# A change to a kernel

A Trainium2 kernel in Tile. Each change is traced through the code before it is run; then its result is given, and at the end why.

## The inputs

From the reference program:

~~~python
D_MODEL = 1024
BATCH = 1
SEQ = 1024
DEPTH = 2
N_MIXERS = 2
N_ATTN_LAYERS = (DEPTH + 1) // 2
N_POOL_LAYERS = DEPTH // 2
N_HEADS = 8
HEAD_DIM = D_MODEL // (2 * N_HEADS)
V_DIM = 2 * HEAD_DIM
QK_WIDTH = 2 * N_HEADS * HEAD_DIM
ROT_DIM = HEAD_DIM // 4
ROPE_THETA = 500000.0
Q_BLOCK = 128
SUBLN_EPS = 1e-5
POOL_WINDOWS = (2, 4, 8, 16)
N_POOL_GROUPS = len(POOL_WINDOWS)
POOL_GROUP_DIM = D_MODEL // N_POOL_GROUPS
N_GROUPS = 4
EXPERTS_PER_GROUP = 8
N_EXPERTS = N_GROUPS * EXPERTS_PER_GROUP
TOP_K = 2
D_EXPERT = D_MODEL // 2
MOE_BLOCK = 128
ROUTER_BIAS_SCALE = 0.01
DEEPNORM_ALPHA = (2 * DEPTH) ** 0.25
DEEPNORM_BETA = (8 * DEPTH) ** -0.25
LN_EPS = 1e-5
CHUNK = 64
EPS = 1e-6
ROPE_THETA_2 = 10000.0
RET_HEADS = 4
RET_HEAD_DIM = 64
RET_WIDTH = RET_HEADS * RET_HEAD_DIM
MLA_HEADS = 8
MLA_NOPE = 64
MLA_ROPE = 32
MLA_V = 64
MLA_WIDTH = MLA_HEADS * MLA_V
MLA_Q_RANK = 256
MLA_KV_RANK = 128
GLA_HEADS = 4
GLA_DK = 32
GLA_DV = 64
GLA_KWIDTH = GLA_HEADS * GLA_DK
def setup_inputs(seed=0):
    out = dict(first_inputs(seed))
    for name, value in second_inputs(seed + 1).items():
        if name != "x":
            out[name + "_2"] = value
    return out
def setup_inputs(seed=0):
    import zlib
    import numpy as np
    out = dict(_drawn_inputs(seed))
    spreads = {}
    factors = {'attn_lk1': 3.566,
     'attn_lq2': 4.2,
     'attn_sub_g': 4.379,
     'pool_scale': 6.112,
     'moe_b_grp_router': 6.973,
     'moe_b_exp_router': 5.045,
     'norm_w_2': 6.9,
     'ada_b_2': 2.87,
     'mla_q_norm_2': 8.0,
     'w_uq_2': 2.723,
     'mla_kv_norm_2': 8.0,
     'gla_b_g2_2': 8.0,
     'gla_norm_2': 8.0,
     'final_norm_2': 2.874}
    for name, (base, spread) in spreads.items():
        noise = np.random.default_rng([zlib.crc32(name.encode()), seed]).standard_normal(out[name].shape)
        drawn = base * np.exp(spread * noise) if base else spread * noise
        out[name] = jnp.asarray(drawn.astype(out[name].dtype))
    for name, factor in factors.items():
        out[name] = (out[name] * factor).astype(out[name].dtype)
    return out
~~~

## The kernel

This version passes the check below. Parts that the changes do not touch are left out, as marked.

~~~python
import math
from contextlib import ExitStack
import numpy as np
import concourse.bass as bass
import concourse.tile as tile
from concourse import mybir
from concourse.bass import ds
F32 = mybir.dt.float32
F32R = mybir.dt.float32r
BF16 = mybir.dt.bfloat16
I32 = mybir.dt.int32
AF = mybir.ActivationFunctionType
# ... lines 13 to 15 left out
S = 1024
D = 1024
P = 128
NT = S // P
KD = D // P
NH = 8
def host_consts():
    c = {}
    f = np.float32
    c["ident"] = np.eye(P, dtype=f)
# ... lines 26 to 53 left out
    same = ch[:, None] == ch[None, :]
    c["gmask"] = np.stack([(i[None, :] >= i[:, None]) & same, (i[None, :] < i[:, None]) & same], 1).astype(f)
    c["qmask"] = np.where(ch[None, :] > ch[:, None], f(-2.0 ** 100), f(0)).astype(f)
    return c
class Ctx:
    def __init__(self, tc, a):
        self.tc, self.nc, self.a = tc, tc.nc, a
        self.n = 0
    def name(self, s):
        self.n += 1
        return f"{s}_{self.n}"
    def split(self, src, hi, lo, lo_eng=None):
        self.nc.scalar.activation(hi, src, AF.Copy)
        (lo_eng or self.nc.vector).tensor_tensor(lo, src, hi.bitcast(F32), op=ALU.subtract)
    def mm3(self, out, wh, wl, xh, xl, start, stop):
        mm = self.nc.tensor.matmul
# ... lines 70 to 88 stand in the diff
        hi, lo = w[:, 0], w[:, 1]
        for j in range(0, a, a // steps):
            k = slice(j, j + a // steps)
            self.split(raw[:, k], hi[:, k], lo[:, k], lo_eng)
        return hi, lo
    def rsqrt(self, pool, v, shape):
# ... lines 95 to 120 stand in the diff
        return w[:, 0], w[:, 1]
def phase_qkv(g, x_in, v_sb, fill):
    tc, nc, a = g.tc, g.nc, g.a
    w_qkv = a["attn_w_qkv"][0]
    qd, kd = a["qd"], a["kd"]
    with tc.tile_pool(name="p1", bufs=1) as p1, tc.tile_pool(name="p1w", bufs=2) as pw, \
         tc.tile_pool(name="p1ps", bufs=2, space=PSUM) as ps:
        xh = p1.tile([P, KD, S], F32R, name="xh")
        xl = p1.tile([P, KD, S], F32R, name="xl")
        piece = lambda c0: g.load_raw(w_qkv[:, c0:c0 + 256].rearrange("(k p) c -> p k c", p=P), pw, "wraw")
        for t in range(NT):
            if t == 2:
# ... lines 133 to 139 stand in the diff
            for wi, dst in ((0, qd), (1, kd)):
                c0 = wi * D + b * 256
                raw, first = piece(c0) if first is None else first, None
                wh = pw.tile([P, 2, KD, P], F32R, tag="whi", name=g.name("whi"))
                wl = pw.tile([P, 2, KD, P], F32R, tag="wlo", name=g.name("wlo"))
                rv = raw.rearrange("p k (hm j d) -> p j k hm d", hm=4, d=8)
                for j in range(4):
                    g.split(rv[:, j], wh[:, 0].rearrange("p k (j hm d) -> p j k hm d", j=4, d=8)[:, j],
                            wl[:, 0].rearrange("p k (j hm d) -> p j k hm d", j=4, d=8)[:, j])
                g.split(raw.rearrange("p k (hm d) -> p k hm d", hm=4)[:, :, :, 32:64],
                        wh[:, 1].rearrange("p k (hm d) -> p k hm d", hm=4), wl[:, 1].rearrange("p k (hm d) -> p k hm d", hm=4))
                fhl = [[pw.tile([P, S], F32R, tag=tag, name=g.name(tag)) for tag in ("fh", "fl")] for m in range(2)]
                for half in range(2):
                    for m, (fh, fl) in enumerate(fhl):
                        acc = ps.tile([P, 512], F32, tag="acc", name=g.name("acc"), bufs=4)
                        sl = slice(half * 512, half * 512 + 512)
                        for k in range(KD):
                            g.mm3(acc, wh[:, m, k], wl[:, m, k], xh[:, k, sl], xl[:, k, sl], k == 0, k == KD - 1)
# ... lines 158 to 167 left out
                        if wi == 0:
                            nc.scalar.activation(fh[:, sl], f, AF.Copy, scale=0.125)
                            nc.vector.scalar_tensor_tensor(fl[:, sl], f, 0.125, fh[:, sl].bitcast(F32), op0=ALU.mult, op1=ALU.subtract)
                        else:
                            g.split(f, fh[:, sl], fl[:, sl])
                for m, (fh, fl) in enumerate(fhl):
                    for part, src in ((0, fh), (1, fl)):
                        d4 = dst[4 * b:4 * b + 4, part]
                        if m == 0:
                            for j in range(4):
                                nc.sync.dma_start(d4[:, j * 8:j * 8 + 8, :], src[j * 32:j * 32 + 32].bitcast(F32))
                        else:
                            nc.sync.dma_start(d4[:, 32:64, :], src.bitcast(F32))
                fill(3 * b + wi, pw, ps)
            c0 = 2 * D + b * 256
            raw = piece(c0)
            wh, wl = (pw.tile([P, KD, 256], F32R, tag=tag, name=g.name(tag)) for tag in ("whi", "wlo"))
            g.split(raw, wh, wl)
            for t in range(NT):
                acc = ps.tile([P, 512], F32, tag="acc", name=g.name("acc"), bufs=4)
                for k in range(KD):
                    g.mm3(acc[:, :256], xh[:, k, t * P:t * P + P], xl[:, k, t * P:t * P + P], wh[:, k], wl[:, k], k == 0, k == KD - 1)
                nc.scalar.activation(v_sb[b][:, t], acc[:, :256], AF.Copy)
            fill(3 * b + 2, pw, ps)
class Attention:
# ... lines 193 to 196 left out
    def lambdas(self, pc):
# ... lines 198 to 202 left out
        for j, nm in enumerate(("attn_lq1", "attn_lk1", "attn_lq2", "attn_lk2")):
# ... lines 204 to 217 left out
        nc.vector.tensor_copy(self.idb, g.ident)
# ... lines 219 to 223 left out
    def load(self, h):
        g, nc, a = self.g, self.g.nc, self.g.a
        qk = self.qk[h] = []
        for m in range(2):
            r = 2 * h + m
            q, kh, kl = (self.pk[h % 2].tile([P, S], F32R, tag=f"{n}{m}", name=g.name(n)) for n in ("q", "kh", "kl"))
            nc.sync.dma_start(q.bitcast(F32), a["qd"][r].rearrange("s d t -> (s d) t"))
            for half in range(2):
                nc.sync.dma_start(kh[64 * half:64 * half + 64].bitcast(F32), a["kd"][r, 0])
                nc.sync.dma_start(kl[64 * half:64 * half + 64].bitcast(F32), a["kd"][r, 1])
            qk.append((q, kh, kl))
    def tile(self):
        return self.PS.tile([P, S], F32, tag="S", name=self.g.name("S"), bufs=3)
    def scores(self, h, i):
# ... lines 238 to 246 left out
        else:
            s_m = [self.tile() for _ in range(2)]
# ... lines 249 to 264 left out
        for m in range(2):
            p = pp.tile([P, 512 if small else S], F32, tag=f"p{m}{sz}", name=g.name("p"), bufs=2 if m else 3)
            nc.scalar.activation(p[:, :n], s_m[m][:, :n], AF.Exp, bias=mx[:, m:m + 1], accum_out=sm[m])
            p_m.append(p)
# ... lines 269 to 275 left out
    def turn(self, p, i):
        g, nc = self.g, self.g.nc
        pT = []
        for j0 in range(0, i + 1, 4):
            n = min(4, i + 1 - j0)
            s = self.half()
            for j in range(n):
                nc.tensor.transpose(s[:, j * P:j * P + P], p[:, (j0 + j) * P:(j0 + j) * P + P], g.ident)
# ... lines 284 to 288 left out
            pT.append(x)
# ... lines 290 to 299 left out
    def norm(self, h):
# ... lines 301 to 314 left out
        G.tensor_tensor(r0, self.s0.pop(h), g.mone, op=ALU.pow)
# ... lines 316 to 321 left out
    def norm_last(self, k):
        g, nc, pp, B = self.g, self.g.nc, self.pp, self.g.nc.vector
        h, two = NH - 1, slice(k, NT - k, NT - 1 - 2 * k)
# ... lines 325 to 334 left out
        tp = self.half().rearrange("p (k d) -> p k d", d=P)
        for j in range(2):
            nc.tensor.transpose(tp[:, j], o[:, j], g.ident)
        nc.scalar.activation(self.oT[:, h].rearrange("p (k d) -> p k d", d=P)[:, two], tp[:, 0:2], AF.Copy, scale=self.sub_g)
    def turn_out(self, h):
        nc, o = self.g.nc, self.oraw.pop(h)
        tp = self.tile()
        for k in range(NT):
            nc.tensor.transpose(tp[:, k * P:k * P + P], o[:, k], self.g.ident)
        nc.scalar.activation(self.oT[:, h], tp, AF.Copy, scale=self.sub_g)
    def run(self, oT, fill):
        g, tc = self.g, self.g.tc
        self.oT = oT
        with tc.tile_pool(name="p2k", bufs=1) as pk, tc.tile_pool(name="p2c", bufs=1) as pc, tc.tile_pool(name="p2p", bufs=2) as self.pp, \
             tc.tile_pool(name="p2ps", bufs=4, space=PSUM) as self.PS:
            self.pk.append(pk)
# ... lines 351 to 354 left out
            for n in range(4 * NH + 2):
                for kind, step, lag in order:
# ... lines 357 to 361 left out
                    if step == 0:
                        if kind == "long" and k == 0:
                            if h + 1 < NH:
                                self.load(h + 1)
# ... lines 366 to 371 left out
                    else:
                        self.out(st.pop((kind, u)), h, i)
# ... lines 374 to 386 left out
def layer_norm(g, pool, z, dst, gb, eps=1e-5):
# ... lines 388 to 397 left out
    for c in range(2):
        sl = slice(c * 512, c * 512 + 512)
# ... lines 400 to 409 left out
    rs = g.rsqrt(pool, v, [P, 1])
    sh = pool.tile([P, 1], F32, tag="ln_sh", name=g.name("sh"))
    nc.vector.scalar_tensor_tensor(sh, mv[:, 0:1], -1.0, rs, op0=ALU.mult, op1=ALU.mult)
    return rs, sh
def norm_apply(g, z, stats, gb):
    nc = g.nc
    rs, sh = stats
    nc.scalar.activation(z, z, AF.Identity, scale=rs, bias=sh)
    nc.vector.tensor_mul(z, z, gb[:, 0])
    nc.gpsimd.tensor_tensor(z, z, gb[:, 1], op=ALU.add)
def load_gb(g, pool, tag, layer, n):
    gb = pool.tile([P, 2, D], F32, tag=tag, name=g.name("gb"))
    for j, a in enumerate((g.a["ln_g"], g.a["ln_b"])):
# ... lines 423 to 428 stand in the diff
        self.wr = pool.tile([P, KD, 36], F32, tag="wr", name=g.name("wr"))
        nc.sync.dma_start(self.wr[:, :, 0:4], a["moe_w_grp_router"][layer].rearrange("(k p) c -> p k c", p=P))
        nc.sync.dma_start(self.wr[:, :, 4:36], a["moe_w_exp_router"][layer].rearrange("(k p) c -> p k c", p=P))
        self.br = pool.tile([P, 36], F32, tag="br", name=g.name("br"))
        nc.sync.dma_start(self.br[:, 0:4], a["moe_b_grp_router"][layer:layer + 1].broadcast_to([P, 4]))
# ... lines 434 to 455 stand in the diff
        hv = self.h[t].rearrange("p (k d) -> p k d", d=P)
        for q in range(2):
            tp = ps.tile([P, 4, P], F32, tag="tp", name=g.name("tp"))
            for k in range(4):
                nc.tensor.transpose(tp[:, k], hv[:, 4 * q + k], g.ident)
            nc.scalar.activation(hT[:, 4 * q:4 * q + 4], tp, AF.Copy)
        nc.scalar.dma_start(self.hd[t * P:(t + 1) * P], self.h[t])
        return hT
    def logits(self, t, hT, ps):
        g, nc = self.g, self.g.nc
        lp = ps.tile([P, 512], F32, tag="tp", name=g.name("lp"))
        for k in range(KD):
            nc.tensor.matmul(lp[:, :36], hT[:, k], self.wr[:, k], start=k == 0, stop=k == KD - 1)
# ... lines 469 to 472 left out
    def temp(self, pool, lead, T, trail, n, dt=F32):
        lead, trail = tuple(lead), tuple(trail)
        x = pool.tile([P, math.prod(lead + (4,) + trail)], dt, tag="t_" + n, name=self.g.name(n))
        shape = lead + (T,) + trail
        names = [f"d{j}" for j in range(len(shape))]
        return x[:, 0:math.prod(shape)].rearrange(f"p ({' '.join(names)}) -> p {' '.join(names)}", **dict(zip(names, shape)))
    def onehot(self, pool, src, n, tab, tag):
        g, nc, T = self.g, self.g.nc, src.shape[1]
        mx = self.temp(pool, (), T, (), tag + "mx")
        nc.vector.tensor_reduce(mx, src, axis=AX.X, op=ALU.max)
        oh = self.temp(pool, (), T, (n,), tag + "oh")
        nc.vector.tensor_tensor(oh, src, mx[:, :, None].broadcast_to([P, T, n]), op=ALU.is_equal)
# ... lines 485 to 489 left out
    def route(self, t0, t1, pool, ps):
        g, nc = self.g, self.g.nc
        T, B = t1 - t0, nc.vector
        ts = slice(t0, t1)
        lg = self.lg[:, ts]
        if t0 == 0:
# ... lines 496 to 500 left out
            self.sg = pool.tile([P, 2, 32], F32, name=g.name("sg"))
            self.sums(ps, "tb", bufs=2)
        t_ = lambda a, b, n, dt=F32: self.temp(pool, a, T, b, n, dt)
        bc = lambda ap, shape: ap.broadcast_to(shape)
# ... lines 505 to 519 left out
        for s in range(1, t1):
            lo = max(s, t0)
            nc.tensor.matmul(pos[:, lo - t0:T], g.ones_bf, self.M[:, lo - s:t1 - s], start=False, stop=s == t1 - 1)
# ... lines 523 to 526 left out
        if t1 == NT:
            self.slots()
# ... lines 529 to 558 left out
    def windows(self, pool, t0, t1):
        g, B, T, ts = self.g, self.g.nc.vector, t1 - t0, slice(t0, t1)
        Bm = self.temp(pool, (2,), T, (3, 32), "Bm")
        for k in range(2):
            shape = [P, T, 2, 32]
            B.tensor_tensor(Bm[:, k, :, 0:2], self.OH[:, k, ts, None, :].broadcast_to(shape),
                            g.tcode[:, k, ts, :, None].broadcast_to(shape), op=ALU.mult)
        A = self.temp(pool, (2,), T, (P,), "A")
        shape = [P, 2, T, P]
        B.tensor_tensor(A, g.iota[:, None, None, :].broadcast_to(shape), self.pos[:, :, ts, None].broadcast_to(shape), op=ALU.is_equal)
# ... lines 569 to 576 left out
        for k in range(2):
            for t in range(t0, t1):
                self.g.nc.tensor.matmul(out, A[:, k, t - t0], Bm[:, k, t - t0], start=k + t == 0, stop=k == 1 and t == NT - 1)
    def slots(self):
        self.g.nc.vector.tensor_scalar(self.idx, self.tb, 2.0 * S, None, op0=ALU.add)
    def slot_gates(self):
        B = self.g.nc.vector
        B.tensor_copy(self.sg[:, 0], self.tg[:, 0])
        B.tensor_scalar(self.sg[:, 1], self.tb[:, 1], -1.0 * S, ALPHA, op0=ALU.is_lt, op1=ALU.mult)
    def gather(self, xg, idx):
        self.g.nc.gpsimd.indirect_dma_start(out=xg, out_offset=None, in_=self.hd,
            in_offset=bass.IndirectOffsetOnAxis(ap=idx, axis=0), bounds_check=S - 1, oob_is_err=False)
    def x_t(self, xg, pool, ps):
# ... lines 590 to 596 stand in the diff
        acc = [ps.tile([P, 512], F32, tag=f"acc{j}", name=g.name("gu")) for j in range(2)]
        for kb in range(2):
            if kb == 1 and between is not None:
                between()
            for j, w in enumerate((wg, wu)):
# ... lines 602 to 608 stand in the diff
        sg = pool.tile([P, 512], F32, tag="sgu", name=g.name("sgu"))
        nc.scalar.activation(sg, acc[0], AF.Silu)
        nc.vector.tensor_mul(sg, sg, acc[1])
        return sg
    def turn_mid(self, sg, pool, ps):
        g, nc = self.g, self.g.nc
# ... lines 615 to 638 stand in the diff
                                          bounds_check=2 * S - 1, oob_is_err=False)
        if no_dep is not None:
            for o in no_dep:
                g.tc.declare_no_dep(st.ins, o.ins, reason="other rows")
            no_dep.append(st)
    def run(self, xgs, ahead):
        g, nc, tc, a, l = self.g, self.g.nc, self.g.tc, self.g.a, self.l
        wg, wu, wd = a["moe_w_gate"][l], a["moe_w_up"][l], a["moe_w_down"][l]
        near = dict(reuse_waits="tile")
        with tc.tile_pool(name=g.name("moe"), bufs=2, **near) as pool, tc.tile_pool(name=g.name("moeps"), bufs=2, space=PSUM, **near) as ps:
            for x in xgs:
                nc.gpsimd.memset(x, 0.0)
            no_dep = []
            buf = lambda e: xgs[e % 4]
            down = lambda e, mid: self.down(None, mid, buf(e), self.sg[:, :, e:e + 1], self.idx[:, 1, e:e + 1], pool, ps, no_dep)
            gather = lambda e: self.gather(buf(e), self.idx[:, 0, e:e + 1])
            for e in range(3):
# ... lines 656 to 667 stand in the diff
                    gather(e + 3)
                sg = nsg
            down(31, self.turn_mid(sg, pool, ps))
        spare = ahead()
        with tc.tile_pool(name=g.name("more"), bufs=1, **near) as pool, tc.tile_pool(name=g.name("moreps"), bufs=1, space=PSUM, **near) as ps:
            self.wp = OnePiece(g, *spare)
            nr = nc.values_load(self.nround[0:1, 0:1], min_val=0, max_val=7, skip_runtime_bounds_check_because="a count of comparisons")
            with tc.For_i(0, nr, 1):
                xg = pool.tile([P, D], F32, tag="xg", name=g.name("xg"))
                nc.gpsimd.memset(xg, 0.0)
                nc.vector.tensor_scalar(self.pos, self.pos, -float(P), None, op0=ALU.add)
                self.sums(ps, "tb", bufs=2)
                for t0 in (0, 4):
                    self.gates(self.windows(self.rt, t0, t0 + 4), t0, t0 + 4)
                self.slots()
                self.slot_gates()
                with tc.For_i(0, 32, 1) as e:
# ... lines 685 to 687 left out
                    nc.vector.tensor_copy(gc, self.sg[:, :, ds(e, 1)])
                    self.gather(xg, ic[:, 0])
                    x = self.x_t(xg, pool, ps)
                    one = lambda w: w[ds(e, 1)].rearrange("o r c -> (o r) c")
                    sg = self.gate_up(one(wg), one(wu), x, pool, ps)
                    self.down(one(wd), self.turn_mid(sg, pool, ps), xg, gc, ic[:, 1], pool, ps, None)
# ... lines 694 to 698 left out
def consts(g, pool, tmp):
    nc, a = g.nc, g.a
    g.ident = pool.tile([P, P], F32, name="ident")
    nc.sync.dma_start(g.ident, a["ident"])
# ... lines 703 to 720 left out
def proj_piece(w, j):
    n, kb = divmod(j, 2)
    return w[kb * 512:kb * 512 + 512, n * 512:n * 512 + 512].rearrange("(k p) c -> p k c", p=P)
def proj_ln(g, W, act, order, late, h, gb, moe, released, fill=None, first=None):
# ... lines 725 to 727 left out
    with tc.tile_pool(name=g.name("pl"), **near) as pool, tc.tile_pool(name=g.name("plps"), space=PSUM, **near) as ps:
        def cut(t):
            if t == 0 and first is not None:
                ah, al = first[:, 0], first[:, 1]
            else:
                ah, al = (pool.tile([P, KD, P], F32R, tag=tag, name=g.name(tag)) for tag in ("ah", "al"))
            n = KD // len(act)
            for ks in firsts if t == 0 else (order,):
                for j in range(len(act)):
                    k = [x for x in ks if x // n == j]
                    if k:
                        k0, k1 = min(k), max(k) + 1
                        with tc.high_priority(100) if t == 0 and first is not None else ExitStack():
                            g.split(act[j][:, k0 - j * n:k1 - j * n, t * P:t * P + P], ah[:, k0:k1], al[:, k0:k1])
            return ah, al
        def mm(acc, a, n, ks):
            for k in ks:
                wh, wl = W[2 * n + k // 4]
                g.mm3(acc, a[0][:, k], a[1][:, k], wh[:, k % 4], wl[:, k % 4], k == order[0], k == order[-1])
        a = cut(0)
        for t in range(NT):
            z = h[t]
            acc = [ps.tile([P, 512], F32, tag=f"acc{n}", name=g.name("acc"), bufs=1) for n in range(2)]
            nxt = cut(t + 1) if t + 1 < NT else None
# ... lines 752 to 767 left out
            a = nxt
            if fill is not None:
                fill(t, pool)
        moe.logits(NT - 1, moe.turn(NT - 1, ps, pool), ps)
def t_gemm(g, wh, wl, col, xh, xl, acc, nk=KD):
    for k in range(nk):
        g.mm3(acc, wh[:, k, col:col + P], wl[:, k, col:col + P], xh[:, k], xl[:, k], k == 0, k == nk - 1)
class Pooling:
    order = (3, 2, 1, 0)
    def __init__(self, g, wp, H, R):
        self.g, self.wp, self.H, self.R = g, wp, H, R
    def load(self, gi, tag):
        a = self.g.a
        return self.g.load_raw(a["pool_w_grp"][0].rearrange("g (c p) d -> p (g c) d", p=P) if gi is None else
                            a["pool_w_in"][0][:, gi * 256:gi * 256 + 256].rearrange("(k p) c -> p k c", p=P), self.R, tag)
    def start(self):
        self.ws = [self.wp.split(self.load(gi, tag)) for gi, tag in zip(self.order, ("r4", "r5"))]
# ... lines 785 to 788 left out
        acc = ps.tile([P, 512], F32, tag="acc", name=g.name("acc"))
# ... lines 790 to 805 left out
    def group(self, gi, ps):
        g, nc = self.g, self.g.nc
        ph, pl = (self.R.tile([P, 2, S], F32R, tag=tag, name=g.name("ph")) for tag in ("r6", "r7"))
        for m in range(2):
            g.split(self.chunk(gi, m), ph[:, m], pl[:, m])
        gh, gl = (x[:, 2 * gi:2 * gi + 2] for x in self.wg)
        for m in range(2):
            for half in range(2):
                acc = ps.tile([P, 512], F32, tag="acc", name=g.name("acc"))
                sl = slice(half * 512, half * 512 + 512)
                t_gemm(g, gh, gl, m * P, ph[:, :, sl], pl[:, :, sl], acc, 2)
                nc.scalar.activation(self.chunk(gi, m)[:, sl], acc, AF.Copy, scale=self.ls[:, 2 * gi + m:2 * gi + m + 1])
    def run(self, x, pool, ps, last_load, after):
        g, nc, a = self.g, self.g.nc, self.g.a
        with g.tc.issue_after(last_load):
            raws = [self.load(self.order[2], "r7"), self.load(None, "r5")]
        self.mavg = pool.tile([P, 4, 16], F32, name="mavg")
        nc.sync.dma_start(self.mavg, a["mavg"])
        self.ls = pool.tile([P, KD], F32, name="ls")
        nc.sync.dma_start(self.ls, a["pool_scale"].rearrange("o (k p) -> p (o k)", p=P))
        self.y = [self.H.tile([P, 4, S], F32, tag="wcut", name=g.name("yT")) for _ in range(2)]
        jm = [(j, m) for j in range(2) for m in range(2)]
        acc = [ps.tile([P, 512], F32, tag="acc", name=g.name("acc")) for _ in jm]
        for part in range(2):
            sl = slice(part * 256, part * 256 + 256)
            for (j, m), c in zip(jm, acc):
                t_gemm(g, *self.ws[j], m * P, *(y[:, :, sl] for y in x[0]), c[:, sl])
        for (j, m), c in zip(jm, acc):
# ... lines 834 to 837 left out
        w, self.wg = (self.wp.split(raw) for raw in raws)
        raw = self.load(self.order[3], "r4")
        for j in (2, 3):
# ... lines 841 to 844 left out
            if j == 2:
                w = self.wp.split(raw)
# ... lines 847 to 851 left out
def mod_rows(g, layer, blk, pool, buf, state):
    nc, a = g.nc, g.a
    if "c" not in state:
        c = pool.tile([P, KD], F32, tag="c", name="c_raw", bufs=1)
        nc.sync.dma_start(c, a["c_2"].rearrange("o (k p) -> p (o k)", p=P))
        ce = pool.tile([P, KD], F32, tag="ce", name="c_exp", bufs=1)
        nc.scalar.activation(ce, c, AF.Exp, scale=-1.0)
# ... lines 859 to 865 left out
    sl = slice(blk * 512, blk * 512 + 512)
    s = pool.tile([P, 512], F32, tag="adas", name=g.name("adas"))
    for kb in range(4):
        w = buf().rearrange("p (k c) -> p k c", k=2)
        nc.sync.dma_start(w, a["ada_w_2"][layer, kb * 256:kb * 256 + 256, sl].rearrange("(k p) c -> p k c", p=P))
        for k in range(2):
            ck = c[:, 2 * kb + k:2 * kb + k + 1]
            if kb + k == 0:
# ... lines 874 to 877 left out
def mod_store(g, md, pool, ps, state):
# ... lines 879 to 881 left out
    layer, sl, s = state.pop("sum")
    acc = ps.tile([P, 512], F32, tag="tp", name=g.name("mod"))
# ... lines 884 to 888 left out
def rope_tables(g, pool, rd, part):
# ... lines 890 to 894 left out
    sl = slice(part * n, part * n + n)
# ... lines 896 to 899 left out
    for j in range(2):
# ... lines 901 to 910 left out
        nc.scalar.activation(cs[:, 0], an, AF.Sin, scale=0.5)
# ... lines 912 to 916 left out
class Second:
# ... lines 918 to 922 left out
    def h(self, shape, dtype=F32):
        return self.H.tile(shape, dtype, tag="wcut", name=self.g.name("h"))
    def r(self, j, shape, dtype=F32):
        return self.R.tile(shape, dtype, tag=f"r{j}", name=self.g.name("r"))
    def load_mod(self, l, pool, tag, tmp, ttag):
        g, nc = self.g, self.g.nc
        self.mod = pool.tile([P, 2, D], F32, tag=tag, name=g.name("mod"))
        nw = tmp.tile([P, D], F32, tag=ttag, name=g.name("nw"))
        nc.sync.dma_start(self.mod[:, 0], self.md[l:l + 1, D:2 * D].broadcast_to([P, D]))
        nc.sync.dma_start(self.mod[:, 1], self.md[l:l + 1, 0:D].broadcast_to([P, D]))
        nc.sync.dma_start(nw, g.a["norm_w_2"][l:l + 1].broadcast_to([P, D]))
        nc.vector.scalar_tensor_tensor(self.mod[:, 0], self.mod[:, 0], 1.0, nw, op0=ALU.add, op1=ALU.mult)
    def start_layer(self):
        self.x2 = [[self.h([P, KD, 512], F32R) for part in range(2)] for half in range(2)]
# ... lines 937 to 949 left out
    def turn_input(self, t, hn, tp=None):
        g, nc = self.g, self.g.nc
        if tp is None:
            tp = self.PS.tile([P, S], F32, tag="tp", name=g.name("tp"))
        tp = tp.rearrange("p (k t) -> p k t", t=P)
# ... lines 955 to 957 left out
    def piece(self, c0, raw=None):
        g, nc = self.g, self.g.nc
        if raw is None:
            raw = self.raw_pool.tile([P, KD, P], F32, tag="wraw", name=g.name("wraw"))
# ... lines 962 to 965 left out
        hi, lo = (self.W.tile([P, KD, P], F32R, tag=tag, name=g.name(tag)) for tag in ("whi", "wlo"))
# ... lines 967 to 973 left out
    def tcol(self, tag="A"):
        wh, wl = self.next_piece()
        acc = self.ps(tag)
# ... lines 977 to 981 left out
    def natural(self, dst):
# ... lines 983 to 985 left out
        tp = self.ps("B").rearrange("p (t c) -> p t c", c=P)
# ... lines 987 to 989 left out
    def first_tiles(self, feed):
        accs = [self.ps("A") for _ in self.first]
# ... lines 992 to 998 left out
    def rope64(self, acc, dst):
# ... lines 1000 to 1002 left out
        for q in range(4):
            src = slice(32 * (q ^ 1), 32 * (q ^ 1) + 32)
# ... lines 1005 to 1016 left out
    def store_mix(self, v, z, chunk, eng=None):
        g, nc = self.g, self.g.nc
        (eng or nc.vector).tensor_tensor(z, v, z, op=ALU.mult)
        hi, lo = self.t4("tb"), self.t4("lo")
# ... lines 1021 to 1099 left out
        nc.scalar.activation(ab, ab, AF.Exp, scale=-1.0)
# ... lines 1101 to 1110 left out
        nc.scalar.activation(en, cum, AF.Exp, scale=-1.0)
# ... lines 1112 to 1170 left out
    def mixers(self, feed):
        g, nc, a, l = self.g, self.g.nc, self.g.a, self.l
        with ExitStack() as es:
# ... lines 1174 to 1177 left out
            accs = self.first_tiles(feed)
# ... lines 1179 to 1273 left out
    def mla(self, late, early):
        g, nc, a, l = self.g, self.g.nc, self.g.a, self.l
        B = nc.vector
        scale = 96.0 ** -0.5
# ... lines 1278 to 1286 left out
        for k in range(2):
            raw = self.uq[:, k]
# ... lines 1289 to 1303 left out
        def rotary(grp):
            f, u, hi = t4("tb"), t4("z"), t4("p")
# ... lines 1306 to 1325 left out
        def heads(pair):
# ... lines 1327 to 1336 left out
            for q in range(2):
                h = 2 * pair + q
                src = acc[64 * q:64 * q + 64]
# ... lines 1340 to 1400 left out
        for n in range(len(todo) + 4):
# ... lines 1402 to 1411 left out
            if n in (42, 52, 58):
                raws = self.load_out((n - 42) // 8, [early.tile([P, 2, 512], F32, tag=f"wq{j}", name=g.name("wo")) for j in range(2)])
                if n < 58:
                    self.split_out(n // 50, raws, nc.gpsimd)
        self.split_out(2, raws, None)
        self.split_out(3, self.load_out(3, [t4("p").rearrange("p (k c) -> p k c", k=2) for _ in range(2)]), None)
    def attend_scores(self, qs, ks, i, sm, pool, late):
# ... lines 1419 to 1422 left out
        q = slice(i * P, i * P + P)
# ... lines 1424 to 1433 left out
        p = late.tile([P, 512], F32, tag="ps", name=g.name("ps"), bufs=2) if small else self.t4("p")
        nc.scalar.activation(p[:, :n], s[:, :n], AF.Exp, bias=mx, accum_out=sm)
        return p
    def attend_sums(self, pair, sums, pool):
        g, nc = self.g, self.g.nc
        nc.vector.reciprocal(sums, sums)
        tp = self.PSs.tile([P, 512], F32, tag="S", name=g.name("rt"))
        nc.tensor.transpose(tp[0:16, 0:P], sums.rearrange("p h t -> p (h t)"), g.ident)
        r = pool.tile([16, P], F32, tag="rt", name=g.name("rt"))
        nc.scalar.activation(r, tp[0:16, 0:P], AF.Copy)
        nc.sync.dma_start(self.rrd[pair].rearrange("h (t c) -> (h t) c", c=P), r)
        rb = self.t4("lo")
# ... lines 1446 to 1448 left out
    def attend_turn(self, p, i, pT):
        g, nc = self.g, self.g.nc
        for j0 in range(0, i + 1, 4):
            j1 = min(j0 + 4, i + 1)
            tp = self.PSt.tile([P, 4, P], F32, tag="T", name=g.name("T"))
            for j in range(j0, j1):
                nc.tensor.transpose(tp[:, j - j0], p[:, j * P:j * P + P], g.ident)
            if i < 4:
                nc.scalar.activation(pT[:, j0:j1], tp[:, 0:j1 - j0], AF.Copy)
            else:
                g.split(tp[:, 0:j1 - j0], pT[:, j0:j1, 0], pT[:, j0:j1, 1])
    def attend_short(self, pT, i, h, vf, u):
# ... lines 1461 to 1465 left out
        r = slice(64 * (h % 2), 64 * (h % 2) + 64)
        nc.scalar.activation(u[0:64, i * P:i * P + P], o[r, 0:P], AF.Copy)
    def attend_out(self, pT, i, h, vv, u):
# ... lines 1469 to 1472 left out
        sl = slice(i * P, i * P + P)
        nc.scalar.activation(u[:, sl], o[:, 0:P], AF.Copy)
        nc.vector.tensor_add(u[:, sl], o[:, P:2 * P], u[:, sl])
    def load_out(self, piece, raws):
        nc, a, l = self.g.nc, self.g.a, self.l
        n, kb = divmod(piece, 2)
        for q in range(2):
            r0 = kb * 512 + q * 256
            nc.sync.dma_start(raws[q], a["w_out_2"][l][r0:r0 + 256, n * 512:n * 512 + 512].rearrange("(k p) c -> p k c", p=P))
        return raws
    def split_out(self, piece, raws, lo_eng):
        if piece == 0:
            self.wo = []
        hi, lo = (self.r(s, [P, 4, 512], F32R) for s in ((6, 7), (0, 3), (4, 5), (1, 2))[piece])
        for q in range(2):
            self.g.split(raws[q], hi[:, 2 * q:2 * q + 2], lo[:, 2 * q:2 * q + 2], lo_eng)
        self.wo.append((hi, lo))
    def load_mix(self, t, pool):
        g, nc = self.g, self.g.nc
        m = pool.tile([P, 2, KD, P], F32R, tag="mx", name=g.name("mx"))
# ... lines 1493 to 1496 left out
    def products(self, acc, m, n, ks):
        for k in ks:
            wh, wl = self.wo[2 * n + k // 4]
            self.g.mm3(acc[:, n * 512:n * 512 + 512], m[:, 0, k], m[:, 1, k], wh[:, k % 4], wl[:, k % 4], k == 0, k == 5)
# ... lines 1501 to 1508 left out
    def first_pieces(self, raws):
        self.first = [self.piece(c0, raw) for c0, raw in zip(self.todo, raws)]
    def layer(self, feed, xres, finish):
# ... lines 1512 to 1517 left out
        if finish is None:
            self.l += 1
            self.weights()
        else:
            self.wes.enter_context(self.pool("ofill", 1, side="right")).tile([P, 4, D], F32, name=g.name("fill"))
        with self.pool("ox", 2) as pool, self.pool("om", 2, side="right") as pm, self.pool("oc", 1) as pc, self.pool("owr", 2) as self.raw_pool, self.pool("oxps", 2, space=PSUM) as self.PS:
            hn = [pool.tile([P, D], F32, tag="hn", name=g.name("hn"))]
            x = pool.tile([P, D], F32, tag="x", name=g.name("x"))
            ms = [self.load_mix(t, pm) for t in range(2)]
            accs = [self.PS.tile([P, S], F32, tag="acc", name=g.name("acc")) for t in range(2)]
            for n in range(2):
                for t in range(2):
                    self.products(accs[t], ms[t], n, (0, 1, 2, 3, 4, 6, 7))
            for t in range(2):
                for n in range(2):
                    self.products(accs[t], ms[t], n, (5,))
            gt = pc.tile([P, D], F32, tag="gt", name=g.name("gt"))
            for t in range(NT):
                if t > 0:
                    hn.append(pool.tile([P, D], F32, tag="hn", name=g.name("hn")))
                    x = pool.tile([P, D], F32, tag="x", name=g.name("x"))
                if t > 1:
                    ms.append(self.load_mix(t, pm))
                    accs.append(self.PS.tile([P, S], F32, tag="acc", name=g.name("acc")))
                    for n in range(2):
                        self.products(accs[t], ms[t], n, (0, 1, 2, 3, 4, 6, 7, 5))
                nc.sync.dma_start(x, xres[t * P:t * P + P])
                if t == 0:
                    nc.sync.dma_start(gt, self.md[l:l + 1, 2 * D:3 * D].broadcast_to([P, D]))
                    if finish is None:
                        self.load_mod(l + 1, pc, "mod", pool, "hn")
                        self.start_layer()
                self.output(t, x, accs[t], gt, hn[t])
                if finish is not None:
# ... lines 1552 to 1560 left out
def b2_consts(g, pool, tmp):
    nc, a = g.nc, g.a
    def load(name, shape):
        t = pool.tile(shape, F32, name="c_" + name)
        nc.sync.dma_start(t, a[name])
        return t
    g.r_dm = load("r_dm", [P, 4, P])
    g.r_kw = load("r_kw", [P, 4])
    g.r_qw = load("r_qw", [P, 2, P])
    g.r_sd = load("r_sd", [P, 2])
    g.bones = load("bones", [P, P])
    g.tri16 = load("tri16", [P, P])
    g.gmask = load("gmask", [P, 2, P])
# ... lines 1574 to 1583 left out
    nc.vector.tensor_copy(g.idb, g.ident)
# ... lines 1585 to 1590 left out
def program(tc, a, out):
    nc = tc.nc
    g = Ctx(tc, a)
    dram = lambda name, shape: nc.dram_tensor(name, shape, F32).ap()
    a["qd"], a["kd"] = dram("qd", (16, 2, 64, S)), dram("kd", (16, 2, 64, S))
    hd, h2d, yd = dram("hd", (S, D)), dram("h2d", (S, D)), dram("yd", (2 * S, D))
    hd1, yd1 = dram("hd1", (S, D)), dram("yd1", (2 * S, D))
    md, zd, mixd, rd = dram("md", (2, 3 * D)), dram("zd", (512, S)), dram("mixd", (2, D, S)), dram("rd", (2, 2, P, S))
    qrd, rrd = dram("qrd", (2, 2, P, S)), dram("rrd", (4, 2, S))
    x1d, x2d = dram("x1d", (S, D)), dram("x2d", (S, D))
# ... lines 1601 to 1603 left out
    rows = lambda ap, t: ap[t * P:t * P + P]
    with pool_of("const") as cp, ExitStack() as r2:
        with pool_of("tmp") as tmp:
            consts(g, cp, tmp)
        near = lambda name, bufs, **kw: tc.tile_pool(name=g.name(name), bufs=bufs, reuse_waits="tile", **kw)
        right, st = ExitStack(), ExitStack()
        with pool_of("pk0") as pk, pool_of("v") as vp:
# ... lines 1611 to 1614 left out
            def fill(j, pool, ps):
# ... lines 1616 to 1620 left out
                elif j == 11:
                    at.load(0)
# ... lines 1623 to 1625 left out
            ep, raws = ex.enter_context(near("ex", 4, side="right")), []
            at.run(oT, lambda h: raws.append(g.load_raw(proj_piece(a["attn_w_o"][0], h - 4), ep, "w")) if h >= 4 else None)
        H, R = r2.enter_context(near("H", 4)), r2.enter_context(near("R", 1))
        cut, slots = (H, "wcut"), [(R, f"r{j}") for j in (4, 5, 6)]
        spare = lambda: (R.tile([P, 2048], F32, tag="r3", name=g.name("wraw")), H.tile([P, 2, 2048], F32R, tag="wcut", name=g.name("wcut")))
        moe_slots = lambda wx: slots + [(wx, "w")] * 3 + [(R, f"r{j}") for j in (2, 7, 3)]
        W = [g.split_w(raw, *cut, steps=n) for raw, n in zip(raws, (4, 2, 1, 1))]
        ex.close()
        first = R.tile([P, 2, KD, P], F32R, tag="r0", name=g.name("first"))
        pairs = lambda j=0: [R.tile([P, 2, D], F32, tag=f"r{j}", name=g.name("h")) for j in (j, 1, 2, 3)]
        single = lambda hs: [x[:, j] for x in hs for j in range(2)]
        xg_bufs = lambda: single([R.tile([P, 2, D], F32, tag=f"r{j}", name=g.name("xg")) for j in range(2)])
# ... lines 1638 to 1641 left out
        wp = Weights(g, slots, cut)
        with near("rt", 1) as rt:
            moe = Moe(g, 0, wp, rt, h, hd, yd)
            gb = load_gb(g, R, "r7", 0, 0)
            moe.prefetch(3)
            def released():
                right.close()
                wp.use(moe_slots(right.enter_context(near("wx", 3, side="right"))), 3)
                moe.prefetch(3)
            proj_ln(g, W, [oT], tuple(range(8)), 1, h, gb, moe, released, lambda t, pool: rope_tables(g, pool, rd, t) if t < 4 else None, first)
            pooling = Pooling(g, wp, H, R)
            def ahead():
                right.close()
                pooling.start()
                gbs.append(load_gb(g, R, "r6", 0, 1))
                return spare()
            gbs = []
            moe.run(xg_bufs(), ahead)
        wp.use(slots[:2])
        with near("pm", 2) as pool, near("pmps", 4, space=PSUM) as ps:
            with near("hT", 1, side="right") as tp:
                x2 = [[tp.tile([P, KD, 512], F32R, name=f"pool_{half}{part}") for part in range(2)] for half in range(2)]
                with near("cb0ps", 2, space=PSUM) as tps:
                    h = single(pairs())
                    for t in range(NT):
                        if t % 2 == 0:
                            y = H.tile([P, 2, 2, D], F32, tag="wcut", name=g.name("y"))
# ... lines 1669 to 1675 stand in the diff
                pooling.run(x2, pool, ps, moe.yload.ins, lambda: out_piece(*cut))
            w1 = ExitStack()
            wx = w1.enter_context(near("wo", 2, side="right"))
            out_piece(wx, "w")
            out_piece(wx, "w")
            out_piece(*cut)
        wp.use(slots)
        with near("rt1", 1) as rt:
            moe1 = Moe(g, 1, wp, rt, h, hd1, yd1)
            gb = load_gb(g, R, "r7", 1, 0)
            moe1.prefetch(3)
            order = tuple(2 * gi + m for gi in pooling.order for m in range(2))
            proj_ln(g, W, pooling.y, order, 2, h, gb, moe1, lambda: None)
            w1.close()
            wp.use(moe_slots(right.enter_context(near("wx1", 3, side="right"))), 3)
            gbs, L = [], Second(g, H, R, md, zd, mixd, rd, qrd, rrd, x2d)
            def ahead():
                right.close()
                w0 = R.tile([P, 2, KD, P], F32, tag="r0", name=g.name("w0"))
# ... lines 1695 to 1699 left out
                gbs.append(load_gb(g, R, "r6", 1, 1))
# ... lines 1701 to 1703 left out
        with ExitStack() as cb:
# ... lines 1705 to 1707 left out
            def feed(q):
                for n in range(2 * q + 3 if q else 0, 2 * q + 5):
                    if n < NT:
                        y = R.tile([P, 2, D], F32, tag=f"r{(0, 1, 2, 3, 7)[n % 5]}", name=g.name("y"))
                        xs.append(y[:, 0])
                        stats.append(moe1.combine(n, y, xs[n], pool))
                    if 0 <= n - 1 < NT:
                        norm_apply(g, xs[n - 1], stats[n - 1], gbs[0])
                        nc.sync.dma_start(rows(x1d, n - 1), xs[n - 1])
                    if 0 <= n - 2 < NT:
                        hn.append(L.take_input(n - 2, xs[n - 2], pool))
# ... lines 1719 to 1723 left out
        def finish(t, x, y, pool):
            if t == 0:
                L.fn = pool.tile([P, D], F32, tag="fn", name="fn", bufs=1)
                nc.sync.dma_start(L.fn, a["final_norm_2"][None, :].broadcast_to([P, D]))
            rs = L.rms(x, y, pool)
            nc.vector.scalar_tensor_tensor(y, x, rs, L.fn, op0=ALU.mult, op1=ALU.mult)
            nc.sync.dma_start(rows(out, t), y)
        L.layer(L.feed, x2d, finish)
        L.wes.close()
def kernel(**inputs):
# ... lines 1734 to 1741 left out
    for name, v in arrays.items():
        key = name[5:] if name.startswith("in_k_") else name[3:]
        args[key] = nc.dram_tensor(name, v.shape, mybir.dt.from_np(v.dtype), kind="ExternalInput").ap()
    out = nc.dram_tensor("out_0_dram", (1, S, D), F32, kind="ExternalOutput").ap()
# ... lines 1746 to 1749 left out
~~~

## The check

Each version is built for the chip and then run in the instruction-level simulator with its race detector on. The run must end, and the outputs must be finite and agree with the reference within bounds. A version can fail by a data race, a semaphore race, a deadlock, NaN or inf, wrong values, a read of memory that it has not written, or a refusal by the build. The simulator fills memory that was never written with NaN and refuses most reads of bytes that still belong to an earlier tile. Tile gives a tile its slot at its first write; tiles of one tag take their slots in the order in which the code first writes them, while other ready work may be reordered; a deadlock over slots is found when the kernel is built.

## Change 1, to the kernel above

~~~diff
--- before.py
+++ after.py
@@ -70,19 +70,19 @@
         mm(out, wh, xh, start=start, stop=False)
         mm(out, wh, xl, start=False, stop=False)
         mm(out, wl, xh, start=False, stop=stop)
-    def transpose_split(self, src, hi, lo, ps, scale=None):
+    def transpose_split(self, src, hi, lo, ps):
         nc = self.nc
         for g in range(2):
             tp = ps.tile([P, 4, P], F32, tag="tp", name=self.name("tp"))
             for k in range(4):
-                nc.tensor.transpose(tp[:, k], src[:, 4 * g + k], self.ident)
+                nc.tensor.transpose(tp[:, k], src[4 * g + k], self.ident)
             self.split(tp, hi[:, 4 * g:4 * g + 4], lo[:, 4 * g:4 * g + 4])
-    def load_raw(self, view, pool, tag):
-        raw = pool.tile([P, 2048], F32, tag=tag, name=self.name("wraw"))
-        a, b = view.shape[1:]
-        raw = raw.rearrange("p (a b) -> p a b", b=b)
-        self.nc.sync.dma_start(raw, view)
-        return raw
+    def load_raw(self, view, pool, tag, b=None):
+        return self.load_into(pool.tile([P, 2048], F32, tag=tag, name=self.name("wraw")), view, b)
+    def load_into(self, raw, view, b=None):
+        by = lambda n: raw.rearrange("p (a b) -> p a b", b=n)
+        self.nc.sync.dma_start(by(view.shape[2]), view)
+        return by(b or view.shape[2])
     def split_w(self, raw, pool, tag, lo_eng=None, steps=1):
         a, b = raw.shape[1:]
         w = pool.tile([P, 2, a, b], F32R, tag=tag, name=self.name("wcut"))
@@ -95,26 +95,29 @@
         y = pool.tile(shape, F32, tag="rs_y", name=self.name("rs_y"))
         self.nc.gpsimd.tensor_tensor(y, v, self.mhalf[:, 0:shape[1]], op=ALU.pow)
         return y
+def even_blocks(x):
+    return [x[:, k] for k in range(KD)]
+def pair_blocks(x):
+    v = x.rearrange("p (a q j) -> p a j q", q=P, j=2)
+    return [v[:, k // 2, k % 2] for k in range(x.shape[1] // P)]
 class Weights:
     def __init__(self, g, slots, cut):
         self.g, self.cut = g, cut
         self.use(slots)
     def use(self, slots, turn=0):
         self.slots, self.turn = slots, turn
-    def load(self, view, slot=None):
+    def load(self, view, slot=None, b=None):
         if slot is None:
             slot = self.slots[self.turn % len(self.slots)]
             self.turn += 1
-        return self.g.load_raw(view, *slot)
+        return self.g.load_raw(view, *slot, b)
     def split(self, raw, lo_eng=None):
         return self.g.split_w(raw, *self.cut, lo_eng)
 class OnePiece:
     def __init__(self, g, raw, cut):
         self.g, self.raw, self.cut = g, raw, cut
-    def load(self, view):
-        raw = self.raw.rearrange("p (a b) -> p a b", b=view.shape[2])
-        self.g.nc.sync.dma_start(raw, view)
-        return raw
+    def load(self, view, slot=None, b=None):
+        return self.g.load_into(self.raw, view, b)
     def split(self, raw):
         w = self.cut.rearrange("p s (a b) -> p s a b", b=raw.shape[2])
         self.g.split(raw, w[:, 0], w[:, 1])
@@ -133,7 +136,7 @@
                 first = piece(0)
             xn = pw.tile([P, KD, P], F32, tag=("fh", "fl")[t % 2], name=g.name("xn"))
             nc.sync.dma_start(xn, x_in[t * P:(t + 1) * P, :].rearrange("p (k d) -> p k d", d=P))
-            g.transpose_split(xn, xh[:, :, t * P:(t + 1) * P], xl[:, :, t * P:(t + 1) * P], ps)
+            g.transpose_split(even_blocks(xn), xh[:, :, t * P:(t + 1) * P], xl[:, :, t * P:(t + 1) * P], ps)
         rope = p1.tile([64, 2, S], F32, name="rope")
         nc.sync.dma_start(rope, a["rope1"])
         for b in range(4):
@@ -423,6 +426,12 @@
         g.nc.sync.dma_start(gb[:, j], a[layer, n:n + 1].broadcast_to([P, D]))
     return gb
 class Moe:
+    @staticmethod
+    def rows(w, kb):
+        return w[kb * 512:kb * 512 + 512].rearrange("(a p j) c -> p a (j c)", p=P, j=2), 512
+    @staticmethod
+    def down_rows(w, kb):
+        return w[kb * 256:kb * 256 + 256].rearrange("(a p j) c -> p a (j c)", p=P, j=2), D
     def __init__(self, g, layer, wp, pool, h, hd, yd):
         self.g, self.l, self.wp, self.rt, self.h, self.hd, self.yd = g, layer, wp, pool, h, hd, yd
         a, nc = g.a, g.nc
@@ -434,22 +443,24 @@
         nc.sync.dma_start(self.br[:, 4:36], a["moe_b_exp_router"][layer:layer + 1].broadcast_to([P, 32]))
         self.lg = pool.tile([P, NT, 36], F32, tag="lg", name=g.name("lg"))
         wg, wu, wd = (a[n][layer] for n in ("moe_w_gate", "moe_w_up", "moe_w_down"))
-        rows = lambda w, kb: w[kb * 512:kb * 512 + 512].rearrange("(k p) c -> p k c", p=P)
-        cols = lambda w, n: w[:, n * 512:n * 512 + 512].rearrange("(k p) c -> p k c", p=P)
         self.views, self.raws = [], []
         for e in range(33):
             if e < 32:
-                self.views += [rows(w[e], kb) for kb in range(2) for w in (wg, wu)]
+                self.views += [self.rows(w[e], kb) for kb in range(2) for w in (wg, wu)]
             if e > 0:
-                self.views += [cols(wd[e - 1], n) for n in range(2)]
+                self.views += [self.down_rows(wd[e - 1], kb) for kb in range(2)]
     def prefetch(self, n):
         for _ in range(n):
             left = len(self.views)
-            self.raws.append(self.wp.load(self.views.pop(0), self.wp.slots[(6 if left > 3 else 9) - left] if left < 7 else None))
+            view, b = self.views.pop(0)
+            self.raws.append(self.wp.load(view, self.wp.slots[(6 if left > 3 else 9) - left] if left < 7 else None, b))
     def next_w(self, lo_eng=None):
         if not self.raws:
             self.prefetch(1)
         return self.wp.split(self.raws.pop(0), lo_eng)
+    def one_w(self, piece):
+        view, b = piece
+        return self.wp.split(self.wp.load(view, b=b))
     def turn(self, t, ps, pool):
         g, nc = self.g, self.g.nc
         hT = pool.tile([P, KD, P], F32, tag="hT", name=g.name("hT"), bufs=1)
@@ -590,7 +601,7 @@
         g = self.g
         xh = pool.tile([P, KD, P], F32R, tag="xgh", name=g.name("xgh"))
         xl = pool.tile([P, KD, P], F32R, tag="xgl", name=g.name("xgl"))
-        g.transpose_split(xg.rearrange("p (k d) -> p k d", d=P), xh, xl, ps)
+        g.transpose_split(pair_blocks(xg), xh, xl, ps)
         return xh, xl
     def gate_up(self, wg, wu, x, pool, ps, lo_eng=None, between=None):
         g, nc = self.g, self.g.nc
@@ -602,7 +613,7 @@
                 if w is None:
                     wh, wl = self.next_w(lo_eng)
                 else:
-                    wh, wl = self.wp.split(self.wp.load(w[kb * 512:kb * 512 + 512].rearrange("(k p) c -> p k c", p=P)))
+                    wh, wl = self.one_w(self.rows(w, kb))
                 for k in range(4):
                     kk = 4 * kb + k
                     g.mm3(acc[j], x[0][:, kk], x[1][:, kk], wh[:, k], wl[:, k], kk == 0, kk == KD - 1)
@@ -615,24 +626,23 @@
         hh = pool.tile([P, 4, P], F32R, tag="hh", name=g.name("hh"))
         hl = pool.tile([P, 4, P], F32R, tag="hl", name=g.name("hl"))
         tp = ps.tile([P, 4, P], F32, tag="tp", name=g.name("tp"))
-        sv = sg.rearrange("p (k d) -> p k d", d=P)
-        for k in range(4):
-            nc.tensor.transpose(tp[:, k], sv[:, k], g.ident)
+        for k, b in enumerate(pair_blocks(sg)):
+            nc.tensor.transpose(tp[:, k], b, g.ident)
         g.split(tp, hh, hl)
         return hh, hl
     def down(self, wd, mid, xg, gate, yidx, pool, ps, no_dep):
         g, nc = self.g, self.g.nc
         hh, hl = mid
         y = pool.tile([P, D], F32, tag="yo", name=g.name("yo"))
-        for n in range(2):
-            if wd is None:
-                wh, wl = self.next_w()
-            else:
-                wh, wl = self.wp.split(self.wp.load(wd[:, n * 512:n * 512 + 512].rearrange("(k p) c -> p k c", p=P)))
-            acc = ps.tile([P, 512], F32, tag="accy", name=g.name("accy"))
-            for k in range(4):
-                g.mm3(acc, hh[:, k], hl[:, k], wh[:, k], wl[:, k], k == 0, k == 3)
-            sl = slice(n * 512, n * 512 + 512)
+        cols = [slice(n * 512, n * 512 + 512) for n in range(2)]
+        accs = [ps.tile([P, 512], F32, tag="accy", name=g.name("accy"), bufs=2) for _ in cols]
+        for kb in range(2):
+            wh, wl = self.next_w() if wd is None else self.one_w(self.down_rows(wd, kb))
+            for acc, sl in zip(accs, cols):
+                for j in range(2):
+                    k = 2 * kb + j
+                    g.mm3(acc, hh[:, k], hl[:, k], wh[:, j, sl], wl[:, j, sl], k == 0, k == 3)
+        for acc, sl in zip(accs, cols):
             nc.scalar.activation(y[:, sl], acc, AF.Copy, scale=gate[:, 0])
             nc.vector.scalar_tensor_tensor(y[:, sl], xg[:, sl], gate[:, 1], y[:, sl], op0=ALU.mult, op1=ALU.add)
         st = nc.gpsimd.indirect_dma_start(out=self.yd, out_offset=bass.IndirectOffsetOnAxis(ap=yidx, axis=0), in_=y, in_offset=None,
@@ -656,12 +666,14 @@
                 gather(e)
             nxt = self.x_t(buf(0), pool, ps)
             for e in range(32):
-                x = nxt
-                if e + 1 < 32:
-                    nxt = self.x_t(buf(e + 1), pool, ps)
-                mid = []
-                between = lambda: mid.append(self.turn_mid(sg, pool, ps))
-                nsg = self.gate_up(None, None, x, pool, ps, None if e else nc.gpsimd, between if e else None)
+                x, mid = nxt, []
+                def between():
+                    nonlocal nxt
+                    if e > 0:
+                        mid.append(self.turn_mid(sg, pool, ps))
+                    if e + 1 < 32:
+                        nxt = self.x_t(buf(e + 1), pool, ps)
+                nsg = self.gate_up(None, None, x, pool, ps, None if e else nc.gpsimd, between)
                 if e > 0:
                     down(e - 1, mid[0])
                 if e + 3 < 32:
@@ -1669,7 +1681,7 @@
                         z = h[t]
                         norm_apply(g, z, moe.combine(t, y[:, t % 2], z, pool), gbs[0])
                         sl = slice(t % 4 * P, t % 4 * P + P)
-                        g.transpose_split(z.rearrange("p (k d) -> p k d", d=P), *(x[:, :, sl] for x in x2[t // 4]), tps)
+                        g.transpose_split(even_blocks(z.rearrange("p (k d) -> p k d", d=P)), *(x[:, :, sl] for x in x2[t // 4]), tps)
                 W = []
                 def out_piece(pool, tag):
                     W.append(g.split_w(wp.load(proj_piece(a["pool_w_out"][0], len(W))), pool, tag))
~~~

### Trace

1. The diff, in order.
   - `transpose_split` takes an indexable list and drops `scale`; it uses tag "tp".
   - `load_raw` and the new `load_into` write a [P,2048] raw as `by(view.shape[2])` and return `by(b or ...)`.
   - `even_blocks` and `pair_blocks` are new helpers.
   - `Weights.load` and `OnePiece.load` take `slot` and `b`.
   - `phase_qkv` passes `even_blocks(xn)`.
   - `Moe.rows` and `Moe.down_rows` give new DRAM views; `views` holds pairs; `prefetch` unpacks them; `one_w` is new.
   - `x_t` and `turn_mid` use `pair_blocks`.
   - `down` opens two "accy" banks and loops over row halves.
   - `run` moves `x_t(e + 1)` into `between`.
   - The combine call passes `even_blocks`.

2. Are the `even_blocks` callers unchanged in value? `xn` is [P,8,P], so `x[:, k]` for k = 0..7 is [P,P]. `src[4 * g + k]` reaches indices 0..3 and then 4..7. The combine call rearranges z to [P,8,P] first and gets the same blocks. The printed callers are three, all converted. Value is identical to the old slicing.

3. Gate and up rows. `rows(w, kb)` takes 512 rows as `(a p j) c` with p=128, j=2, so a=2, and row = 512kb + 256a + 2p + j. The output group `(j c)` merges strides 512 and 1 with c=512, one run of 1024 elements. The view is [128,2,1024]; `by(1024)` on 2048 elements is [128,2,1024], so shapes agree. The return is `by(512)`, [128,4,512], where piece k sits at element 512k = 1024a + 512j, so k = 2a + j. All 2048 elements per partition are written by that one DMA before the split reads them.

4. Does the contraction match on the x side? `pair_blocks(xg)` has a=4; block kk is column 256(kk//2) + 2q + kk%2.
   - First: kb=0, k=0: weight row 2p, x column 2q. Equal.
   - Middle: kb=1, k=1, kk=5: weight row 512 + 2p + 1; x column 256·2 + 2q + 1. Equal.
   - Last: kb=1, k=3, kk=7: row 512+256+2p+1; column 768+2q+1. Equal.

   Each transpose puts column index q on partition q, so partition p of `hi[:, kk]` is the row that partition p of `wh[:, k]` holds.

5. Down rows. `down_rows(w, kb)` takes 256 rows, a=1, row = 256kb + 2p + j, with c=1024; the view is [128,1,2048]. `by(2048)` is [128,1,2048], and the return `by(1024)` is [128,2,1024] with j the middle index. `split_w` allocates [P,2,2,1024], 16 KiB per partition, as the old [P,2,4,512] did; `range(0, 2, 2)` covers both pieces in one step. The sg blocks: k = 2kb + j is column 256kb + 2q + j. For kb=1, j=1, k=3: weight row 256+2p+1, mid column 256+2q+1. Equal. Output columns come from `wh[:, j, sl]` in natural order, so `xg[:, sl]` and `y[:, sl]` still line up, and the scatter by rows needs no permutation.

6. Are the strided transposes legal? Each input block is [P,128] fp32 with an element step of 2, 8 bytes. Partitions come only from dim 0 and later dims step along the partition, as the Trainium skill's SBUF page requires; the largest column is 768+254+1 = 1023, inside the row. The output `tp[:, k]` is contiguous fp32. The SBUF line cost of a step is speed only.

7. The two open accumulation groups. `accs` are two [P,512] fp32 tiles, 2 KiB each, so one bank each. On acc n, start is set at k=0 (the first of three matmuls in `mm3`) and stop at k=3; the matmuls of the two accs alternate by kb. Could one start clear the other's bits? The Trainium skill's PSUM page says the zero region is the one bank written, and two live tiles hold different banks. Closed by the two separate "accy" slots. The transposes inside `between` go to "tp" banks while acc0 and acc1 are open, again separate banks.

8. PSUM space. In "moeps": acc0 2, acc1 2, tp 2, accy 2, eight banks as before. In "moreps" with bufs=1: acc0 1, acc1 1, tp 1, accy now 2, "tb" with bufs=2, giving 7. The body of `sums` and the lines around the inner loop are left out; the printed tags leave one bank. Fits on what is printed.

9. Does holding two accy slots block? In a `down`, the allocations precede evacuation, but both slots are available once the previous `down` has run its ACT and DVE reads. Those reads need only that down's matmuls, which stand earlier on the TensorE queue. No cycle, and the same holds for bufs=2 in "moreps".

10. The moved `x_t`. In trip e, the order in the code is gate/up kb=0, `turn_mid(sg)`, `x_t(buf(e+1))`, kb=1. Tags xgh and xgl have 2 slots: x(e) in one; x(e+1) takes the slot of x(e-1), whose last reader is gate_up(e-1), earlier on the queue. Does it wait for its own gather? At e=0, buf(1) comes from the starting gathers; at e=2, buf(3) from `gather(e + 3)` in trip 0; at e=30, buf(31) from trip 28. `gather(e+3)` overwrites buf (e-1)%4 after `down(e-1)` read it, and x_t(e-1) is long past. Tile tracks those reads, so no unordered access appears.

11. Scope of the closure. `nonlocal nxt` binds run's `nxt`, assigned before the loop; `x, mid = nxt, []` captures the current x before `between` replaces it. e=0 skips `turn_mid`, so `sg` is not read before assignment. e=31 skips `x_t`. `gate_up` calls it at kb=1 exactly once, so `mid[0]` exists for e>0.

12. Order of weights. Views per e: four gate/up, then two downs of e-1; consumption is gate_up(e), then down(e-1), the same counts as before. `left = len(self.views)` is still taken before the pop, so the last six slots are 0,1,2,6,7,8 as before. `between` takes no "wcut" slot, so first-write order of raw and cut tiles is unchanged.

13. The runtime loop. `one_w` calls `load(view, b=b)`, which both classes accept. `OnePiece.load` returns [P,4,512] or [P,2,1024]; `cut.rearrange(..., b=raw.shape[2])` on [P,2,2048] gives matching splits. `Weights.load` passes `b` fourth, where `load_raw` takes it; other callers leave it None and get the old shape.

14. Forecast. The riskiest new access is the permuted contraction, closed by the row equalities of steps 4 and 5. Next is the extra bank in "moreps", closed by the count of 7 on printed tags. No fault was met; a pass is expected.

Verdict before the run: it passes the check (chance of passing: 88 in 100).

### Result

The version passed the check. It also gave the right result on a Trainium2 chip.

## Why change 1 passed

A near version deadlocked:

~~~text
DeadlockException: Deadlock detected!
Tile accy_2138_11455 (needed by I-11465, InstMatmult from kernel.py::70) is waiting for a slot of tag 'accy' of pool 'moreps_2116' (bufs=1); all of that tag's slots are held by accy_2137_11454.
If the tiles on a line above must be live at the same time, raise bufs= for their tag or give some of them another tag.
  line 1758, in kernel: with tile.TileContext(nc) as tc:
~~~

From that version to this one:

~~~diff
--- before.py
+++ after.py
@@ -636,5 +636,5 @@
         y = pool.tile([P, D], F32, tag="yo", name=g.name("yo"))
         cols = [slice(n * 512, n * 512 + 512) for n in range(2)]
-        accs = [ps.tile([P, 512], F32, tag="accy", name=g.name("accy")) for _ in cols]
+        accs = [ps.tile([P, 512], F32, tag="accy", name=g.name("accy"), bufs=2) for _ in cols]
         for kb in range(2):
             wh, wl = self.next_w() if wd is None else self.one_w(self.down_rows(wd, kb))
~~~

The riskiest place is `down` in the runtime loop, where the pool "moreps" is opened with `bufs=1`. The old `down` opened one "accy" tile, ran all its matmuls and evacuated it before opening the next, so one slot was enough.

The new loop nests `for acc, sl in zip(accs, cols)` inside `for kb in range(2)`. Each acc receives matmuls in both kb trips and is read after the loop, so both must be live at once. With the pool's single slot, the second acc's first matmul waits for the first acc's release. That release needs the first acc's kb=1 matmuls, whose weights `OnePiece.split` writes into the one `cut` tile that the second acc's kb=0 matmuls must read first.

The near version shows this: an `InstMatmult` (I-11465) needs accy_2138 while accy_2137 holds all slots of 'accy' in 'moreps_2116' (bufs=1). The only differing text is `bufs=2` on the `ps.tile` call. It gives that tag two slots and breaks the cycle. "moeps" has bufs=2 already, and the message names only 'moreps_2116'.

The rule comes from the message: tiles live at the same time need bufs for their tag, or other tags. The contraction order agrees too: weight row 256a + 2p + j meets `pair_blocks` column 256a + 2q + j.

The trace in hindsight. The forecast was right. Steps 7 to 9 decided it: two live "accy" tiles, `bufs=2` counted in "moreps", no cycle; that the pool's default of 1 would have deadlocked is not spelled out. Step 2 is false in its count: "The printed callers are three". `even_blocks` has two printed callers, and for those two the value is that of the old slicing; the third caller of `transpose_split`, in `x_t`, uses `pair_blocks`, whose blocks differ from the old slicing. Step 9 is false: "Those reads need only that down's matmuls". The ACT reads also need `gate` and a free "yo" slot for `y`; the build found no cycle there. Step 9's "ACT and DVE reads" is wrong as well: only the ACT copies read the "accy" tiles, while the DVE `scalar_tensor_tensor` reads `xg`, `gate` and `y`. Step 8's "moreps" total rested partly on the left-out body of `sums`; the build's acceptance settles the space.

To carry over. When a change makes one loop fill two accumulator tiles of one tag before either is read, check the slot count of that tag in every pool the function is called with, a pool with `bufs=1` above all.
